# A change to a kernel

A Trainium2 kernel in raw Bass. Each change is traced through the code before it is run; then its result is given, and at the end why.

## The inputs

From the reference program:

~~~python
D_MODEL = 1024
BATCH = 1
SEQ = 256
DEPTH = 2
MEM_LEN = 256
EPS = 1e-6
SB_HEADS = 8
SB_HEAD_DIM = 64
SB_WIDTH = SB_HEADS * SB_HEAD_DIM
SB_BLOCK = 128
GLA_HEADS = 4
GLA_DK = 64
GLA_DV = 128
GLA_KW = GLA_HEADS * GLA_DK
GLA_VW = GLA_HEADS * GLA_DV
GLA_GATE_RANK = 16
GLA_GATE_TAU = 16.0
GLA_CHUNK = 64
CA_HEADS = 4
CA_HEAD_DIM = 128
CA_WIDTH = CA_HEADS * CA_HEAD_DIM
N_BRANCH = 3
IN_SPLITS = (SB_WIDTH, SB_WIDTH, SB_WIDTH, GLA_KW, GLA_KW, GLA_VW, GLA_GATE_RANK, GLA_VW, CA_WIDTH, N_BRANCH * D_MODEL)
IN_WIDTH = 3 * SB_WIDTH + 2 * GLA_KW + 2 * GLA_VW + GLA_GATE_RANK + CA_WIDTH + N_BRANCH * D_MODEL
D_FF = 2816
N_EXPERTS = 8
TOP_K = 2
D_FF_EXPERT = 3584
N_DENSE = (DEPTH + 1) // 2
N_MOE = DEPTH // 2
kernel_name = 'hybrid_sb_gla_memxattn_moe_trunk'
_drawn_inputs = setup_inputs
def setup_inputs(seed: int = 0) -> dict:
    key = jax.random.key(seed)
    ks = jax.random.split(key, 24)
    f32 = jnp.float32
    L = DEPTH
    def nrm(k, shape, fan_in):
        return jax.random.normal(k, shape, f32) * (fan_in ** -0.5)
    def gain(k, shape):
        return 1.0 + 0.1 * jax.random.normal(k, shape, f32)
    return {
        'x': jax.random.normal(ks[0], (BATCH, SEQ, D_MODEL), f32),
        'mem': jax.random.normal(ks[1], (BATCH, MEM_LEN, D_MODEL), f32),
        'mix_norm_g': gain(ks[2], (L, D_MODEL)),
        'w_in': nrm(ks[3], (L, D_MODEL, IN_WIDTH), D_MODEL),
        'sb_q_g': gain(ks[4], (L, SB_HEAD_DIM)),
        'sb_k_g': gain(ks[5], (L, SB_HEAD_DIM)),
        'gla_a_up': nrm(ks[6], (L, GLA_GATE_RANK, GLA_KW), GLA_GATE_RANK),
        'gla_a_b': 0.1 * jax.random.normal(ks[7], (L, GLA_KW), f32),
        'gla_o_g': gain(ks[8], (L, GLA_DV)),
        'ca_q_g': gain(ks[9], (L, CA_HEAD_DIM)),
        'ca_k_g': gain(ks[10], (L, CA_HEAD_DIM)),
        'mem_norm_g': gain(ks[11], (L, D_MODEL)),
        'w_mem_kv': nrm(ks[12], (L, D_MODEL, 2 * CA_WIDTH), D_MODEL),
        'w_br_sb': nrm(ks[13], (L, SB_WIDTH, D_MODEL), SB_WIDTH),
        'w_br_gla': nrm(ks[14], (L, GLA_VW, D_MODEL), GLA_VW),
        'w_br_ca': nrm(ks[15], (L, CA_WIDTH, D_MODEL), CA_WIDTH),
        'w_out': nrm(ks[16], (L, D_MODEL, D_MODEL), D_MODEL),
        'ffn_norm_g': gain(ks[17], (L, D_MODEL)),
        'ff_w_gate_up': nrm(ks[18], (N_DENSE, D_MODEL, 2 * D_FF), D_MODEL),
        'ff_w_down': nrm(ks[19], (N_DENSE, D_FF, D_MODEL), D_FF),
        'moe_w_router': nrm(ks[20], (N_MOE, D_MODEL, N_EXPERTS), D_MODEL),
        'moe_w_gate_up': nrm(ks[21], (N_MOE, N_EXPERTS, D_MODEL, 2 * D_FF_EXPERT), D_MODEL),
        'moe_w_down': nrm(ks[22], (N_MOE, N_EXPERTS, D_FF_EXPERT, D_MODEL), D_FF_EXPERT),
    }
def setup_inputs(seed=0):
    import zlib
    import numpy as np
    out = dict(_drawn_inputs(seed))
    spreads = {}
    factors = {'ca_q_g': 2.844}
    for name, (base, spread) in spreads.items():
        noise = np.random.default_rng([zlib.crc32(name.encode()), seed]).standard_normal(out[name].shape)
        drawn = base * np.exp(spread * noise) if base else spread * noise
        out[name] = __import__('jax').numpy.asarray(drawn.astype(out[name].dtype))
    for name, factor in factors.items():
        out[name] = (out[name] * factor).astype(out[name].dtype)
    return out
~~~

## The kernel

This version passes the check below. Parts that the changes do not touch are left out, as marked.

~~~python
from contextlib import ExitStack
import concourse.bass as bass
from concourse import mybir
F32 = mybir.dt.float32
F32R = mybir.dt.float32r
I32 = mybir.dt.int32
U32 = mybir.dt.uint32
ALU = mybir.AluOpType
ACT = mybir.ActivationFunctionType
AX = mybir.AxisListType
P = 128
SEQ, DM, MEM = 256, 1024, 256
NT = SEQ // P
KT = DM // P
LAYERS = 2
EPS = 1e-6
BW = 512
SB_HEADS, SB_DH = 8, 64
GLA_HEADS, GLA_DK, GLA_DV, GLA_CHUNK, GATE_RANK, GATE_TAU = 4, 64, 128, 64, 16, 16.0
CA_HEADS, CA_DH = 4, 128
BRANCHES = 3
D_FF, EXPERTS, D_EXP = 2816, 8, 3584
C_SBQ, C_SBK, C_SBV, C_GQK, C_GV = 0, BW, 2 * BW, 3 * BW, 4 * BW
C_GA = C_GV + GLA_HEADS * GLA_DV
C_GR = C_GA + GATE_RANK
C_CAQ = C_GR + GLA_HEADS * GLA_DV
C_GATE = C_CAQ + CA_HEADS * CA_DH
SLAB = 1024
RAW, SPLIT = 5, 5
AHEAD = SPLIT - 1
CA_DELAY = 6
GROUP = 4
EXP_RAW, EXP_SPLIT = 21, 4
EXP_AHEAD = EXP_SPLIT - 1
FF_BLOCKS = [(c, min(BW, D_FF - c)) for c in range(0, D_FF, BW)]
FF_PARTS = [FF_BLOCKS[:3], FF_BLOCKS[3:]]
FF_KT = 3 * BW // P
STEPS = D_EXP // BW
HT = BW // P
GU = KT * BW // SLAB
EXP_SLABS = STEPS * (2 * GU + HT)
assert EXP_SLABS % EXP_RAW == 0 and EXP_SLABS % EXP_SPLIT == 0
CAP = P
OVER = 3
SLOTS = EXPERTS + OVER
TURNS = 4
BIAS = 32
GAINS = 16 * LAYERS * 9
class Product:
    def __init__(self, name, layer, kind, lhs, slabs, width, banks, taker):
        self.name, self.layer, self.kind, self.lhs = name, layer, kind, lhs
        self.slabs, self.width, self.banks, self.taker = slabs, width, banks, taker
        n = len(slabs)
        if name.startswith("branch") or name == "out":
            sizes = [min(GROUP, n - i) for i in range(0, n, GROUP)]
        elif name == "ff_down":
            sizes = [GROUP] + [1] * (n - 2 * GROUP) + [GROUP]
        else:
            sizes = [1] * n
        self.set_groups(sizes, {i for i, k in enumerate(sizes) if k > 1})
    def set_groups(self, sizes, by_tile):
        self.groups = [range(sum(sizes[:i]), sum(sizes[:i + 1])) for i in range(len(sizes))]
        self.by_tile = by_tile
        self.last_by_tile = len(sizes) - 1 in by_tile
def product_table(w_in, w_mem_kv, w_br, w_out, ff_gu, ff_down, w_router):
    table = []
    def add(name, layer, kind, lhs, slabs, width, banks, taker):
        p = Product(name, layer, kind, lhs, slabs, width, banks, taker)
        p.first = sum(len(q.slabs) for q in table)
        p.end = p.first + len(slabs)
        p.before = [q for q in table if q.banks & banks][-3:]
        p.nth = sum(q.taker == taker for q in table) + 1
        table.append(p)
# ... lines 74 to 76 left out
    def cols(name, layer, w, c, width, lhs, taker, pair=None):
        if pair is None:
            pair = turn[0] % 2
            turn[0] += 1
        v = w.rearrange("(k p) n -> p k n", p=P)[:, :, c:c + width]
        if width < 256:
            slabs = [v]
        else:
            n = SLAB // width
            slabs = [v[:, k:k + n, :] for k in range(0, KT, n)]
        add(name, layer, "cols", lhs, slabs, width, pairs[pair], taker)
    def rows(name, layer, w, r, n, lhs, banks):
        slabs = [w[r + P * k:r + P * (k + 1), :] for k in range(n)]
        add(name, layer, "rows", lhs, slabs, DM, banks, "rows")
# ... lines 91 to 112 left out
def trunk(nc, x_in, mem_in, mix_norm_g, w_in, sb_q_g, sb_k_g, gla_a_up, gla_a_b, gla_o_g, ca_q_g,
# ... lines 114 to 118 left out
    PRE = len(flat)
# ... lines 120 to 122 left out
    with ExitStack() as ctx:
        def sb(name, shape, dt=F32):
            return ctx.enter_context(nc.sbuf_tensor(name, shape, dt))
        def sem(name):
            return ctx.enter_context(nc.semaphore(name))
# ... lines 128 to 160 left out
        r1 = sb("r1", [P, 8192], F32R)
# ... lines 162 to 165 left out
        def view(a, *dims):
            n = 1
            for d in dims:
                n *= d
            v = scr[:, a:a + n]
            names = "abc"[:len(dims)]
            if len(dims) == 1:
                return v
            return v.rearrange(f"p ({' '.join(names)}) -> p {' '.join(names)}",
                               **{k: d for k, d in zip(names[1:], dims[1:])})
# ... lines 176 to 198 left out
        def sm(a, *dims):
            n = 1
            for d in dims:
                n *= d
            v = small[:, a:a + n]
            return v if len(dims) == 1 else v.rearrange("p (a b) -> p a b", b=dims[1])
        E = EXPERTS
# ... lines 206 to 217 left out
        pa = ctx.enter_context(nc.psum_tensor("pa", [P, 4 * BW], F32))
        ps = ctx.enter_context(nc.psum_tensor("ps", [P, 4 * BW], F32))
        raw_ready = [sem(f"raw_ready{i}") for i in range(RAW)]
        hi_ready, lo_ready, slab_used = sem("hi_ready"), sem("lo_ready"), sem("slab_used")
        taken = {"act": sem("act_took"), "dve": sem("dve_took"), "rows": sem("tile_took")}
        tile_done = sem("tile_done")
# ... lines 224 to 247 left out
        sel_ready, gathered, xg_hi, xg_lo, selt_turned, selt_ready = (sem(n) for n in (
            "sel_ready", "gathered", "xg_hi", "xg_lo", "selt_turned", "selt_ready"))
# ... lines 250 to 254 left out
        def raw_slot(j):
            return w_raw[:, j % RAW, :]
        exp_hi, exp_lo = ([w[:, (PRE + n) % SPLIT, :] for n in range(EXP_SPLIT)]
                          for w in (w_hi, w_lo))
        def fresh(slots):
            n = len(exp_slots)
            return [(v, more_ready[n + k], 0) for k, v in enumerate(slots)]
# ... lines 262 to 265 left out
        W_RAW_SLOT = len(exp_slots)
        exp_slots += [(raw_slot(PRE + n), raw_ready[(PRE + n) % RAW],
                       16 * len(range((PRE + n) % RAW, PRE, RAW))) for n in range(RAW)]
        GATES_SLOT = len(exp_slots)
        exp_slots += fresh([gates[:, 0, :], gates[:, 1, :], gain[:, :]])
# ... lines 271 to 278 left out
            def side():
                while waiting:
                    try:
                        next(waiting[0][1])
                        return
                    except StopIteration:
                        waiting.pop(0)
            def finish(name=None):
                while waiting and (name is None or any(n == name for n, _ in waiting)):
                    side()
# ... lines 289 to 310 left out
        def side_names(p):
            return {"mem_k": ["head"], "sb_q": ["head"], "sb_k": ["head"], "ca_q": ["head"],
                    "sb_v": ["sb"], "gla_r": ["gla", "ca"], "ff_up": ["ff"]}.get(p.name, [])
        NORMED = ("mem_k", "sb_q", "sb_k", "ca_q")
# ... lines 315 to 343 left out
        def pause(n):
            for _ in range(n):
                yield
        def after_norm(p):
            return p is first_gate or p.name == "router"
        def nth_of(name, l):
            return [p.nth for p in table if p.name == name and p.layer == l][0]
        def acts_before(p):
            return sum(q.taker == "act" for q in table[:table.index(p)])
        def residual(name, l, t):
            q = [q for q in table if q.name == name and q.layer == l][-1]
            return NT * (q.nth - 1) + t + 1
        def head_number(p):
            return [q for q in table if q.name in NORMED].index(p) + 1
        def head_dim(p):
            return SB_DH if p.name in ("sb_q", "sb_k") else CA_DH
        def hidden_before(p):
            return sum(len(FF_PARTS[i]) for i in range([q for q in table if q.name == "ff_down"]
                                                       .index(p)))
        def hidden_tile(p):
            c = [q for q in table if q.name == "ff_up"].index(p)
            part = [x for x in FF_PARTS if FF_BLOCKS[c] in x][0]
            return (FF_BLOCKS[c][0] - part[0][0]) // P
        @block.sync
        def _(sp):
# ... lines 369 to 379 left out
            def expert_slabs(e, i):
                gate_up = moe_gate_up[0].rearrange("e (k p) n -> e p k n", p=P)
                j = 0
                def load(src, k):
                    nonlocal j
                    dst, ready, _ = exp_slots[j % EXP_RAW]
                    sp.wait_ge(lo_ready, i * EXP_SLABS + (PRE + j - EXP_RAW + 1))
                    if j == W_RAW_SLOT:
                        sp.wait_ge(lo_ready, PRE)
                    if j == GATES_SLOT:
                        sp.wait_ge(norm_done, NT * (3 * LAYERS))
                    if k > 1:
                        dst = dst.rearrange("p (k n) -> p k n", k=k)
                    sp.dma_start(dst, src).then_inc(ready, 16)
                    j += 1
                def cols(c):
                    n = SLAB // BW
                    for k in range(0, KT, n):
                        load(gate_up[bass.ds(e, 1), :, k:k + n, c:c + BW]
                             .rearrange("e p k n -> p (e k) n"), n)
                def rows(s):
                    for k in range(HT * s, HT * (s + 1)):
                        load(moe_down[0][bass.ds(e, 1), P * k:P * (k + 1), :]
                             .rearrange("e p n -> p (e n)"), 1)
                for s in range(STEPS):
                    cols(BW * s)
                    cols(D_EXP + BW * s)
                    if s > 0:
                        rows(s - 1)
                rows(STEPS - 1)
            sp.wait_ge(merge_step, NT * BRANCHES * LAYERS)
            with sp.Fori(0, EXPERTS) as e:
# ... lines 412 to 426 left out
            def link(ins):
                nonlocal steps
                steps += 1
                ins.then_inc(pool_step, 1)
                pool.wait_ge(pool_step, steps)
            gain_order = [g[l] for l in range(LAYERS) for g in (mem_norm_g, mix_norm_g, ffn_norm_g)]
            def load_gain(k):
                if k > 0:
                    pool.wait_ge(norm_done, NT * k)
                pool.dma_start(gain[:, :], gain_order[k].rearrange("(o d) -> o d", o=1)
                               .broadcast_to([P, DM])).then_inc(gain_loaded, 16)
            def start():
                load_gain(0)
                link(pool.memset(half[:, :], -0.5))
                link(pool.memset(ident[:, :], 0.0))
                pool.affine_select(out=ident[:, :], in_=ident[:, :], compare_op=ALU.not_equal,
                                   fill=1.0, base=0, pattern=[[-1, P]], channel_multiplier=1)\
                    .then_inc(consts, 1)
                pool.wait_ge(consts, 1)
                inverse_root()
                load_gain(1)
# ... lines 448 to 475 left out
            def inverse_root():
                nonlocal norms
                for t in range(NT):
                    norms += 1
                    pool.wait_ge(norm_ms, norms)
                    pool.tensor_tensor(nrstd[:, t:t + 1], nms[:, t:t + 1], half[:, 0:1], ALU.pow)\
                        .then_inc(norm_rs, 1)
                    pool.wait_ge(norm_rs, norms)
            def memory(l):
                inverse_root()
                load_gain(3 * l + 1)
                yield
                yield
            def x_norm(l):
                inverse_root()
                if l == 0:
                    mixer_constants()
                load_gain(3 * l + 2)
            def x_turn(l):
                yield
                yield
            def ffn_norm(l):
                inverse_root()
                if l + 1 < LAYERS:
                    load_gain(3 * l + 3)
                    pool.wait_ge(turn_ready, NT * TURNS * (l + 1))
                    pool.dma_start(hn[:, :, :], memory_in).then_inc(mem_reloaded, 16)
            def product(p, side, finish):
                for _ in p.slabs:
                    side()
                if p.name in NORMED:
                    finish("head")
                    head_norm(NT * BW // head_dim(p), hrs, hms)
            heads = 0
            def head_norm(n, dst, src):
                nonlocal heads
                heads += 1
                pool.wait_ge(head_ms, heads)
                pool.tensor_tensor(dst[:, 0:n], src[:, 0:n], half[:, 0:n], ALU.pow)\
                    .then_inc(head_rs, 1)
                pool.wait_ge(head_rs, heads)
            def head_work():
                yield
                yield
                yield
# ... lines 521 to 567 left out
            def ca_work(l):
                for _ in range(CA_DELAY + 7):
                    yield
            def ff_work():
                yield
            def side_work(p):
                l = p.layer
                for name in side_names(p):
                    yield name, (head_work() if name == "head" else sb_work(l) if name == "sb"
                                 else gla_work(l) if name == "gla" else ca_work(l) if name == "ca"
                                 else ff_work())
# ... lines 579 to 592 left out
        def _(act):
            steps = 0
            def link(ins):
                nonlocal steps
                steps += 1
                ins.then_inc(act_step, 1)
                act.wait_ge(act_step, steps)
            def split(s):
                act.wait_ge(raw_ready[s % RAW], 16 * (s // RAW + 1))
                if s >= SPLIT:
                    act.wait_ge(slab_used, s - SPLIT + 1)
                n = sizes[s]
                act.activation(w_hi[:, s % SPLIT, 0:n], raw_slot(s)[:, 0:n], ACT.Copy)\
                    .then_inc(hi_ready, 1)
            done = 0
            def splits_until(n):
                nonlocal done
                while done < min(n, PRE):
                    split(done)
                    done += 1
            visits = 0
            def visit():
                nonlocal visits
                visits += 1
                act.wait_ge(side_ready, visits)
                return visits
            def square(src, t):
                act.activation(gates[:, t, :], src[:, t, :], ACT.Square, accum_out=nms[:, t:t + 1])\
                    .then_inc(norm_sq, 1)
            turns = 0
            def turned(dst, banks, t):
                nonlocal turns
                turns += 1
                act.wait_ge(turn_ready, turns)
                act.activation(dst[:, 0, :, t * P:(t + 1) * P],
                               banks[:, t * DM:(t + 1) * DM].rearrange("p (k t) -> p k t", k=KT),
                               ACT.Copy).then_inc(turn_hi, 1)
            def start():
                for t in range(NT):
                    act.wait_ge(first_tile[t], 16)
                    square(hn, t)
                splits_until(2)
                for t in range(NT):
                    turned(xt0, ps, t)
            def memory(l):
                act.wait_ge(mem_reloaded, 16)
                for t in range(NT):
                    square(hn, t)
                yield
                for t in range(NT):
                    turned(xt0, ps, t)
                yield
            def x_norm(l):
                if l == 0:
                    act.wait_ge(x_loaded, 16)
                for t in range(NT):
                    if l > 0:
                        act.wait_ge(taken["rows"], residual("ff_down", l - 1, t))
                    square(xs, t)
            def x_turn(l):
                yield
                for t in range(NT):
                    turned(xt1, ps, t)
                yield
            def ffn_norm(l):
                last = l == LAYERS - 1
                if not last:
                    turned(xt0, ps, 0)
                act.wait_ge(taken["rows"], residual("out", l, 1))
                square(xs, 1)
                if last:
                    for t in range(NT):
                        turned(xt0, ps, t)
            def edge(p, at):
                if (p.name, at) == ("branch2", "two_used"):
                    turned(xt0, ps, 0)
                elif (p.name, at) == ("out", "first") or (p is first_gate and at == "first"):
                    turned(xt0, ps, 1)
                elif (p.name, at) == ("out", "tile0"):
                    act.wait_ge(taken["rows"], residual("out", p.layer, 0))
                    square(xs, 0)
            def bank(p, t):
                b = min(p.banks)
                return pa[:, (b + t) * BW:(b + t) * BW + p.width]
            gate_use = 0
            table_set = None
            def product(p, side, finish):
# ... lines 680 to 683 left out
                if p.taker != "act":
                    return
                act.wait_ge(slab_used, p.end)
                l = p.layer
                if p.name in NORMED:
# ... lines 689 to 715 left out
            def head_work():
                yield
                yield
                visit()
                yield
            def exp_ln_table():
                nonlocal table_set
                if table_set != "natural_log_exp_and_others":
                    table_set = "natural_log_exp_and_others"
                    act.preload_act_table_set(table_set)
# ... lines 726 to 756 left out
                act.activation(einvT.rearrange("p a b -> p (a b)"), ps[:, 0:BW], ACT.Exp, scale=-1.0)
                act.activation(erev.rearrange("p a b -> p (a b)"), ps[:, BW:2 * BW], ACT.Exp)\
                    .then_inc(gla_exp, 1)
                yield
                visit()
                yield
                yield
                visit()
                act.wait_ge(gla_zero, l + 1)
                for r in (0, GLA_CHUNK):
                    ins = act.activation(
                        scT[r:r + GLA_CHUNK, :, r:r + GLA_CHUNK],
                        ps[r:r + GLA_CHUNK, 2 * BW:4 * BW].rearrange("p (a i) -> p a i", a=8)
                        [:, :, r:r + GLA_CHUNK], ACT.Copy)
                ins.then_inc(gla_sc, 1)
                yield
                yield
                visit()
                for par in range(2):
                    src = ps[:, par * BW:(par + 1) * BW].rearrange("p (b t d) -> p t b d", b=2, t=NT)
                    for dst, func in ((go, ACT.Copy), (sq[:, :, :], ACT.Square)):
                        d = dst.rearrange("p t (b h d) -> p t b h d", b=2, h=2)[:, :, :, par, :]
                        ins = act.activation(d, src, func)
                ins.then_inc(gla_o, 1)
                yield
                yield
                yield
                visit()
                for t in range(NT):
                    act.activation(ot[1][:, 0, :, t * P:(t + 1) * P],
                                   ps[:, t * BW:(t + 1) * BW].rearrange("p (h t) -> p h t", h=4),
                                   ACT.Copy, scale=head_gains[:, l, 2:3]).then_inc(gla_hi, 1)
                yield
            def ca_work(l):
                yield from pause(CA_DELAY)
                exp_ln_table()
                visit()
                act.wait_ge(ca_max, l + 1)
                for a in range(NT * CA_HEADS):
                    if a == CA_HEADS:
                        yield
                    ins = act.activation(probs[:, a, :], ps[:, a * MEM:(a + 1) * MEM], ACT.Exp,
                                         bias=ms[:, a:a + 1], scale=CA_DH ** -0.5,
                                         accum_out=rstd[:, a:a + 1])
                ins.then_inc(ca_exp, 1)
                yield
                yield
                yield
                visit()
                act.activation(pT[:, 0, :, :].rearrange("p h t -> p (h t)"), ps[:, 0:2 * BW],
                               ACT.Copy).then_inc(ca_pt, 1)
                yield
                yield
                visit()
                act.activation(ot[0][:, 0, :, :].rearrange("p h t -> p (h t)"), ps[:, 0:2 * BW],
                               ACT.Copy).then_inc(ca_hi, 1)
                yield
            blocks = 0
            def ff_work(width, k0):
                nonlocal blocks
                blocks += 1
                visit()
                n = width // P
                for t in range(NT):
                    act.activation(ht[:, 0, k0:k0 + n, t * P:(t + 1) * P],
                                   ps[:, t * BW:t * BW + width].rearrange("p (k t) -> p k t", k=n),
                                   ACT.Copy).then_inc(ff_hi, 1)
                yield
            def side_work(p):
                l = p.layer
                for name in side_names(p):
                    yield name, (head_work() if name == "head" else sb_work(l) if name == "sb"
                                 else gla_work(l) if name == "gla" else ca_work(l) if name == "ca"
                                 else ff_work(p.width, hidden_tile(p)))
            in_order(side_work, product, {"start": start, "memory": memory, "x_norm": x_norm,
                                          "x_turn": x_turn, "ffn_tokens": ffn_norm})
            act.preload_act_table_set("exp_and_others")
            act.wait_ge(slab_used, PRE)
            for t in range(NT):
                act.activation(th[:, 0, t, :], hn[:, t, :], ACT.Copy).then_inc(r_hi, 1)
            act.wait_ge(r_assign, 1)
            act.activation(wd, wd, ACT.Exp).then_inc(r_wd, 1)
            act.wait_ge(gathered, 1)
            act.activation(xg[:, 0, :, :].rearrange("p k c -> p (k c)"), ps[:, DM:2 * DM], ACT.Copy)\
                .then_inc(xg_hi, 1)
            act.preload_act_table_set("silu_and_others")
            act.wait_ge(r_table, 1)
            slots = act.value_load(slot_i[0:1, 0:1], min_val=EXPERTS, max_val=SLOTS)
            with act.Fori(0, slots) as i:
                at = i * EXP_SLABS
                j = 0
                def expert_split(n):
                    nonlocal j
                    while j < min(n, EXP_SLABS):
                        s = PRE + j
                        src, ready, before = exp_slots[j % EXP_RAW]
                        act.wait_ge(ready, i * (16 * EXP_SLABS // EXP_RAW)
                                    + (before + 16 * (j // EXP_RAW + 1)))
                        act.wait_ge(slab_used, at + (s - EXP_SPLIT + 1))
                        act.activation(exp_hi[j % EXP_SPLIT], src, ACT.Copy)\
                            .then_inc(hi_ready, 1)
                        j += 1
                expert_split(EXP_AHEAD)
                act.wait_ge(slab_used, at + PRE)
                act.wait_ge(y_cleared, 1)
                act.activation(ysp[:, 0, :], ps[:, 0:DM], ACT.Copy).then_inc(y_hi, 1)
                used = 0
                for s in range(STEPS + 1):
                    if s < STEPS:
                        for _ in range(GU):
                            used += 1
                            expert_split(used + EXP_AHEAD)
                        act.wait_ge(slab_used, at + (PRE + used))
                        if s > 0:
                            act.wait_ge(e_h, i * STEPS + s)
                        act.activation(hs, pa[:, 0:BW], ACT.Silu).then_inc(e_silu, 1)
                    if s == 0:
                        act.wait_ge(selt_turned, i + 1)
                        act.activation(selT, pa[:, 2 * BW:2 * BW + SEQ], ACT.Copy)\
                            .then_inc(selt_ready, 1)
                    else:
                        act.wait_ge(e_turned, i * STEPS + s)
                        act.activation(hts[buf[s - 1]][:, 0, :, :].rearrange("p k c -> p (k c)"),
                                       pa[:, 3 * BW:4 * BW], ACT.Copy).then_inc(e_hi, 1)
                    if s < STEPS:
                        for _ in range(GU):
                            used += 1
                            expert_split(used + EXP_AHEAD)
                    if s == STEPS - 1:
                        act.wait_ge(gathered, i * 2 + 3)
                        act.activation(xg[:, 0, :, :].rearrange("p k c -> p (k c)"),
                                       ps[:, DM:2 * DM], ACT.Copy).then_inc(xg_hi, 1)
                    if s > 0:
                        for _ in range(HT):
                            used += 1
                            expert_split(used + EXP_AHEAD)
            act.wait_ge(slab_used, slots * EXP_SLABS + PRE)
            act.activation(ysp[:, 0, :], ps[:, 0:DM], ACT.Copy).then_inc(y_hi, 1)
        @block.vector
        def _(dve):
            steps = 0
            def link(ins):
                nonlocal steps
                steps += 1
                ins.then_inc(dve_step, 1)
                dve.wait_ge(dve_step, steps)
            done = 0
            def splits_until(n):
                nonlocal done
                while done < min(n, PRE):
                    s, w = done, sizes[done]
                    dve.wait_ge(hi_ready, s + 1)
                    dve.tensor_tensor(w_lo[:, s % SPLIT, 0:w], raw_slot(s)[:, 0:w],
                                      w_hi[:, s % SPLIT, 0:w].bitcast(F32), ALU.subtract)\
                        .then_inc(lo_ready, 1)
                    done += 1
            visits = 0
            def visit():
                nonlocal visits
                visits += 1
                dve.wait_ge(side_ready, visits)
            norms = 0
            def mean_square(t):
                dve.wait_ge(norm_sq, norms + t + 1)
                dve.tensor_scalar(nms[:, t:t + 1], nms[:, t:t + 1], 1.0 / DM, EPS, ALU.mult,
                                  ALU.add).then_inc(norm_ms, 1)
            def normalise(src, t):
                nonlocal norms
                dve.wait_ge(norm_rs, norms + t + 1)
                dve.wait_ge(gain_loaded, 16 * (norms // NT + 1))
                dve.scalar_tensor_tensor(out=hn[:, t, :], in0=src[:, t, :], scalar=nrstd[:, t:t + 1],
                                         in1=gain[:, :], op0=ALU.mult, op1=ALU.mult)\
                    .then_inc(norm_done, 1)
                if t == NT - 1:
                    norms += NT
            turns = 0
            def turned(dst, banks, t):
                nonlocal turns
                turns += 1
                dve.wait_ge(turn_hi, turns)
                dve.tensor_tensor(
                    dst[:, 1, :, t * P:(t + 1) * P],
                    banks[:, t * DM:(t + 1) * DM].rearrange("p (k t) -> p k t", k=KT),
                    dst[:, 0, :, t * P:(t + 1) * P].bitcast(F32), ALU.subtract)\
                    .then_inc(turn_lo, 1)
                if banks is ps and t == NT - 1:
                    dve.wait_ge(turn_lo, turns)
                    dve.sem_inc(side_free, 1)
            def start():
                for t in range(NT):
                    dve.wait_ge(first_tile[t], 16)
                    mean_square(t)
                    normalise(hn, t)
                splits_until(2)
                for t in range(NT):
                    turned(xt0, ps, t)
            def memory(l):
                dve.wait_ge(mem_reloaded, 16)
                for t in range(NT):
                    mean_square(t)
                for t in range(NT):
                    normalise(hn, t)
                yield
                for t in range(NT):
                    turned(xt0, ps, t)
                yield
            def x_norm(l):
                if l == 0:
                    dve.wait_ge(x_loaded, 16)
                for t in range(NT):
                    mean_square(t)
                dve.wait_ge(turn_ready, turns)
                for t in range(NT):
                    normalise(xs, t)
            def x_turn(l):
                yield
                for t in range(NT):
                    turned(xt1, ps, t)
                yield
            def ffn_norm(l):
                last = l == LAYERS - 1
                if not last:
                    turned(xt0, ps, 0)
                mean_square(1)
                normalise(xs, 1)
                if last:
                    for t in range(NT):
                        turned(xt0, ps, t)
            def edge(p, at):
                if (p.name, at) == ("branch2", "two_used"):
                    turned(xt0, ps, 0)
                elif (p.name, at) == ("out", "first") or (p is first_gate and at == "first"):
                    turned(xt0, ps, 1)
                elif (p.name, at) == ("out", "tile0"):
                    mean_square(0)
                    normalise(xs, 0)
            tiles_done = 0
            def take(p, t):
                nonlocal tiles_done
                if t == 0:
                    tiles_done += 1
                    dve.wait_ge(tile_done, tiles_done)
                else:
                    dve.wait_ge(slab_used, p.end)
                count = NT * (p.nth - 1) + t + 1
                if p.name in ("out", "ff_down"):
                    dve.tensor_tensor(xs[:, t, :], pa[:, t * DM:(t + 1) * DM], xs[:, t, :], ALU.add)\
                        .then_inc(taken["rows"], 1)
                    dve.wait_ge(taken["rows"], count)
                    return
                b = int(p.name[-1])
                dve.wait_ge(taken["act"], acts_before(p))
                dst = hn if b == 0 else gates
                dve.tensor_tensor(dst[:, t, :], pa[:, t * DM:(t + 1) * DM], gates[:, t, :], ALU.mult)\
                    .then_inc(taken["rows"], 1)
                dve.wait_ge(taken["rows"], count)
                if b == 0:
                    dve.sem_inc(merge_step, 1)
                else:
                    dve.tensor_tensor(hn[:, t, :], hn[:, t, :], gates[:, t, :], ALU.add)\
                        .then_inc(merge_step, 1)
                    dve.wait_ge(merge_step, NT * (BRANCHES * p.layer + b) + t + 1)
            def product(p, side, finish):
# ... lines 1020 to 1024 left out
                if p.taker != "dve":
                    return
                dve.wait_ge(slab_used, p.end)
                if p.name == "ff_up":
                    b = min(p.banks)
# ... lines 1030 to 1047 left out
            def mean_squares(n, dh, ms):
                nonlocal heads
                heads += 1
                for t in range(NT):
                    ins = dve.tensor_reduce(ms[:, t * n:(t + 1) * n],
                                            sq[:, t, :].rearrange("p (h d) -> p h d", h=n),
                                            AX.X, ALU.add)
                    link(ins)
                dve.tensor_scalar(ms[:, 0:NT * n], ms[:, 0:NT * n], 1.0 / dh, EPS, ALU.mult,
                                  ALU.add).then_inc(head_ms, 1)
# ... lines 1058 to 1230 left out
            def side_work(p):
                l = p.layer
                for name in side_names(p):
                    yield name, (head_work(p) if name == "head" else sb_work(l) if name == "sb"
                                 else gla_work(l) if name == "gla" else ca_work(l) if name == "ca"
                                 else ff_work(p.width, hidden_tile(p)))
# ... lines 1237 to 1298 left out
            def output_lo(n):
                dve.wait_ge(y_hi, n)
                dve.tensor_tensor(ysp[:, 1, :], ps[:, 0:DM], ysp[:, 0, :].bitcast(F32),
                                  ALU.subtract).then_inc(y_lo, 1)
            def add_slot(i):
                dve.wait_ge(scattered, i + 1)
                for t in range(NT):
                    q = (1 - t) * DM
                    dve.scalar_tensor_tensor(out=xs[:, t, :], in0=ps[:, q:q + DM],
                                             scalar=slot_comb[:, t, bass.ds(i, 1)],
                                             in1=xs[:, t, :], op0=ALU.mult, op1=ALU.add)\
                        .then_inc(added, 1)
            with dve.Fori(0, slots) as i:
                at = i * EXP_SLABS
                j = 0
                def expert_split(n):
                    nonlocal j
                    while j < min(n, EXP_SLABS):
                        s = PRE + j
                        dve.wait_ge(hi_ready, at + (s + 1))
                        dve.tensor_tensor(exp_lo[j % EXP_SPLIT], exp_slots[j % EXP_RAW][0],
                                          exp_hi[j % EXP_SPLIT].bitcast(F32), ALU.subtract)\
                            .then_inc(lo_ready, 1)
                        j += 1
                expert_split(EXP_AHEAD)
                output_lo(i + 1)
                used = 0
                for s in range(STEPS + 1):
                    if s < STEPS:
                        for _ in range(GU):
                            used += 1
                            expert_split(used + EXP_AHEAD)
                    if s > 0:
                        dve.wait_ge(e_hi, i * STEPS + s)
                        v = hts[buf[s - 1]][:, :, :, :].rearrange("p s k c -> p s (k c)")
                        dve.tensor_tensor(v[:, 1, :], pa[:, 3 * BW:4 * BW],
                                          v[:, 0, :].bitcast(F32), ALU.subtract).then_inc(e_lo, 1)
                    else:
                        add_slot(i)
                    if s < STEPS:
                        for _ in range(GU):
                            used += 1
                            expert_split(used + EXP_AHEAD)
                        dve.wait_ge(slab_used, at + (PRE + used))
                        dve.wait_ge(e_silu, i * STEPS + (s + 1))
                        if s > 0:
                            dve.wait_ge(e_turned, i * STEPS + s)
                        dve.tensor_tensor(hb, pa[:, BW:2 * BW], hs, ALU.mult).then_inc(e_h, 1)
                    if s == 1:
# ... lines 1348 to 1352 left out
                    if s > 0:
                        for _ in range(HT):
                            used += 1
                            expert_split(used + EXP_AHEAD)
                dve.wait_ge(gathered, i * 2 + 4)
                dve.tensor_copy(xg[:, 1, :, :].rearrange("p k c -> p (k c)"), ps[:, DM:2 * DM])\
# ... lines 1359 to 1362 left out
        def _(pe):
            frees = 0
            def enter():
                nonlocal frees
                if frees:
                    pe.wait_ge(side_free, frees)
                frees += 1
            lhs_of = {"xt0": xt0, "xt1": xt1, "ot0": ot[0], "ot1": ot[1], "ht": ht}
            norms = turns = ffs = 0
            def turn_tokens(normed, banks, t):
                nonlocal norms, turns
                if banks is ps and t == 0:
                    enter()
                if normed:
                    norms += 1
                    pe.wait_ge(norm_done, norms)
                for k in range(KT):
                    ins = pe.transpose(banks[:, t * DM + k * P:t * DM + (k + 1) * P],
                                       hn[:, t, k * P:(k + 1) * P], ident[:, :])
                ins.then_inc(turn_ready, 1)
                turns += 1
            def start():
                pe.wait_ge(consts, 1)
                for t in range(NT):
                    turn_tokens(True, ps, t)
            def memory(l):
                yield
                for t in range(NT):
                    turn_tokens(True, ps, t)
                yield
            def x_norm(l):
                pass
            def x_turn(l):
                yield
                for t in range(NT):
                    turn_tokens(True, ps, t)
                yield
            def ffn_norm(l):
                turn_tokens(True, ps, 0)
                if l == LAYERS - 1:
                    turn_tokens(True, ps, 1)
            def merged_turn(l, t):
                pe.wait_ge(merge_step, NT * (BRANCHES * (l + 1) - 1) + t + 1)
                turn_tokens(False, ps, t)
            def passes(dst, hi, lo, m_hi, m_lo, first, last):
                pe.matmul(dst, hi, m_hi, start=first, stop=False)
                pe.matmul(dst, hi, m_lo, start=False, stop=False)
                return pe.matmul(dst, lo, m_hi, start=False, stop=last)
            def product(p, side, finish):
# ... lines 1412 to 1457 left out
                for g, group in enumerate(p.groups):
                    if g not in p.by_tile:
                        if g == 0:
                            ready(range(NT))
                        multiply(group[0], range(NT)).then_inc(slab_used, 1)
                        side()
                        continue
                    for t in range(NT):
                        if g == 0:
                            ready([t])
                        for i, n in enumerate(group):
                            ins = multiply(n, [t])
                            last = n == group[-1]
                            if t == NT - 1:
                                ins.then_inc(slab_used, 1)
                            elif last and p.kind == "rows" and g == len(p.groups) - 1:
                                ins.then_inc(tile_done, 1)
# ... lines 1475 to 1499 left out
            def mm(dst, a, b, start, stop):
                return pe.matmul(dst, a, b, start=start, stop=stop, skip_group_check=True)
# ... lines 1502 to 1634 left out
                        for h in range(CA_HEADS):
                            at = m * 2 * BW + h * SEQ + t * P
                            ins = pe.transpose(ps[:, at:at + P],
                                               probs[:, t * CA_HEADS + h, m * P:(m + 1) * P],
                                               ident[:, :])
                ins.then_inc(side_ready, 1)
                yield
                yield
                enter()
                pe.wait_ge(ca_pt, l + 1)
                pe.wait_ge(ca_ptv, l + 1)
                for h in range(CA_HEADS):
                    for m in range(NT):
                        ins = mm(ps[:, h * SEQ:(h + 1) * SEQ], cv[:, m, h * CA_DH:(h + 1) * CA_DH],
                                 pT[:, m, h, :], h % 2 == 0 and m == 0, m == NT - 1)
                ins.then_inc(side_ready, 1)
                yield
            def ff_work(width):
                nonlocal ffs
                ffs += 1
                enter()
                pe.wait_ge(ff_h, ffs)
                for t in range(NT):
                    for a in range(width // P):
                        ins = pe.transpose(ps[:, t * BW + a * P:t * BW + (a + 1) * P],
                                           sq[:, t, a * P:(a + 1) * P], ident[:, :])
                ins.then_inc(side_ready, 1)
                yield
            def side_work(p):
                l = p.layer
                for name in side_names(p):
                    yield name, (head_work() if name == "head" else sb_work(l) if name == "sb"
                                 else gla_work(l) if name == "gla" else ca_work(l) if name == "ca"
                                 else ff_work(p.width))
            in_order(side_work, product, {"start": start, "memory": memory, "x_norm": x_norm,
                                          "x_turn": x_turn, "ffn_tokens": ffn_norm})
            enter()
            pe.wait_ge(taken["dve"], table[-1].nth)
            for t in range(NT):
                ins = pe.transpose(ps[:, t * E:(t + 1) * E], logitT[:, t * P:(t + 1) * P],
                                   ident[0:E, 0:E])
            ins.then_inc(side_ready, 1)
            enter()
            pe.wait_ge(r_assign, 1)
            mm(ps[:, 0:E], utri[:, :], assign[:, 0, :], True, True)
            mm(ps[:, E:2 * E], ones[:, :], assign[:, 0, :], False, False)
            mm(ps[:, E:2 * E], utri[:, :], assign[:, 1, :], False, True)
            mm(ps[:, 2 * E:3 * E], ones[:, :], assign[:, 0, :], False, False)
            mm(ps[:, 2 * E:3 * E], ones[:, :], assign[:, 1, :], False, True).then_inc(side_ready, 1)
            def gather(n, h, banks=ps):
                pe.wait_ge(sel_ready, n * NT + NT)
                for k in range(KT):
                    for t in range(NT):
                        ins = mm(banks[:, DM + k * P:DM + (k + 1) * P],
                                 th[:, h, t, k * P:(k + 1) * P], sel[:, t, :],
                                 k % 4 == 0 and t == 0, t == NT - 1)
                ins.then_inc(gathered, 1)
            def scatter(n):
                pe.wait_ge(selt_ready, n + 1)
                pe.wait_ge(y_lo, n + 1)
                for t in range(NT):
                    for c in range(2):
                        for h in range(2):
                            dst = (1 - t) * DM + c * BW
                            ins = mm(ps[:, dst:dst + BW], selT[:, t * P:(t + 1) * P],
                                     ysp[:, h, c * BW:(c + 1) * BW], h == 0, h == 1)
                ins.then_inc(scattered, 1)
            pe.wait_ge(r_hi, NT)
            gather(0, 0)
            pe.wait_ge(r_lo, NT)
            gather(0, 1, pa)
            pe.wait_ge(r_table, 1)
            slots = pe.value_load(slot_i[0:1, 0:1], min_val=EXPERTS, max_val=SLOTS)
            with pe.Fori(0, slots) as i:
                at = i * EXP_SLABS
                j = 0
                def block_of(bank):
                    nonlocal j
                    n = SLAB // BW
                    for q in range(GU):
                        s = PRE + j
                        pe.wait_ge(lo_ready, at + (s + 1))
                        for kk in range(n):
                            k = q * n + kk
                            cols = slice(kk * BW, (kk + 1) * BW)
                            ins = passes(pa[:, bank * BW:(bank + 1) * BW], xg[:, 0, k, :],
                                         xg[:, 1, k, :], exp_hi[j % EXP_SPLIT][:, cols],
                                         exp_lo[j % EXP_SPLIT][:, cols], k == 0, k == KT - 1)
                        ins.then_inc(slab_used, 1)
                        j += 1
                def down(s):
                    nonlocal j
                    pe.wait_ge(e_lo, i * STEPS + (s + 1))
                    for k in range(HT):
                        q = PRE + j
                        pe.wait_ge(lo_ready, at + (q + 1))
                        for c in range(0, DM, BW):
                            ins = passes(ps[:, c:c + BW], hts[buf[s]][:, 0, k, :],
                                         hts[buf[s]][:, 1, k, :],
                                         exp_hi[j % EXP_SPLIT][:, c:c + BW],
                                         exp_lo[j % EXP_SPLIT][:, c:c + BW], s == 0 and k == 0,
                                         s == STEPS - 1 and k == HT - 1)
                        ins.then_inc(slab_used, 1)
                        j += 1
                for s in range(STEPS + 1):
                    if s == 0:
                        pe.wait_ge(xg_hi, i + 1)
                        pe.wait_ge(xg_lo, i + 1)
                    if s < STEPS:
                        if s > 0:
                            pe.wait_ge(e_silu, i * STEPS + s)
                        block_of(0)
                    if s == 0:
                        scatter(i)
                        for t in range(NT):
                            ins = pe.transpose(pa[:, 2 * BW + t * P:2 * BW + (t + 1) * P],
                                               sel[:, t, :].bitcast(F32), ident[:, :])
                        ins.then_inc(selt_turned, 1)
                    else:
                        pe.wait_ge(e_h, i * STEPS + s)
                        if s > 1:
                            pe.wait_ge(e_lo, i * STEPS + (s - 1))
                        for a in range(HT):
                            ins = pe.transpose(pa[:, 3 * BW + a * P:3 * BW + (a + 1) * P],
                                               hb[:, a * P:(a + 1) * P], ident[:, :])
                        ins.then_inc(e_turned, 1)
                    if s < STEPS:
                        block_of(1)
                    if s == 1:
                        pe.wait_ge(added, i * NT + NT)
                    if s == STEPS - 1:
                        gather(i + 1, 0)
                    if s == STEPS:
                        pe.wait_ge(xg_hi, i + 2)
                        gather(i + 1, 1)
                    if s > 0:
                        down(s - 1)
            scatter(slots)
_INS = ["x", "mem", "mix_norm_g", "w_in", "sb_q_g", "sb_k_g", "gla_a_up", "gla_a_b", "gla_o_g",
        "ca_q_g", "ca_k_g", "mem_norm_g", "w_mem_kv", "w_br_sb", "w_br_gla", "w_br_ca", "w_out",
        "ffn_norm_g", "ff_w_gate_up", "ff_w_down", "moe_w_router", "moe_w_gate_up", "moe_w_down"]
def kernel(**inputs):
    import numpy as np
    from concourse import bacc
    from concourse.bass_utils import run_bass_kernel_spmd
    nc = bacc.Bacc("TRN2", target_bir_lowering=False, num_devices=1)
    arrays, args = {}, []
    for name in _INS:
        a = np.ascontiguousarray(inputs[name])
        arrays[f"in_{name}"] = a
        args.append(nc.dram_tensor(f"in_{name}", a.shape, mybir.dt.from_np(a.dtype),
                                   kind="ExternalInput").ap())
    out = nc.dram_tensor("out", [1, SEQ, DM], F32, kind="ExternalOutput").ap()
    trunk(nc, *args, out)
    return run_bass_kernel_spmd(nc, [arrays], core_ids=[0]).results[0]["out"]
~~~

## The check

Each version is built for the chip and then run in the instruction-level simulator with its race detector on. The run must end, and the outputs must be finite and agree with the reference within bounds. A version can fail by a data race, a semaphore race, a deadlock, NaN or inf, wrong values, a read of memory that it has not written, or a refusal by the build. The simulator fills memory that was never written with NaN and refuses most reads of bytes that still belong to an earlier tile.

## Change 1, to the kernel above

~~~diff
--- before.py
+++ after.py
@@ -1762,7 +1762,7 @@
                         block_of(1)
                     if s == 1:
                         pe.wait_ge(added, i * NT + NT)
-                    if s == STEPS - 1:
+                    if s == 2:
                         gather(i + 1, 0)
                     if s == STEPS:
                         pe.wait_ge(xg_hi, i + 2)
~~~

### Trace

1. The diff has one hunk, in the tensor engine's expert loop. `if s == STEPS - 1:` above `gather(i + 1, 0)` becomes `if s == 2:`. It moves 16 matmuls that read `th[:, 0]` and `sel`, write `ps[:, DM:2 * DM]` (banks 2 and 3 of `ps`), wait on `sel_ready` and increment `gathered`. The consumers of `gathered` in the other engines are unchanged.

2. Constants: STEPS = 3584 / 512 = 7, GU = 8 * 512 / 1024 = 4, HT = 4, EXP_SLABS = 7 * 12 = 84, EXP_SPLIT = 4, EXP_AHEAD = 3. The gather moves from s = 6 to s = 2.

3. Could the wait on `sel_ready` hang? For i = 0 the gather waits for 1 * 2 + 2 = 4. The vector block has `if s == 1:` with its body left out (lines 1348 to 1352), so the writer of the next `sel` is not printed and no finding rests on it. If it sits there, it follows `dve.wait_ge(slab_used, at + (PRE + used))` for s = 1, which the tensor engine meets before s = 2. No cycle appears in the printed lines.

4. Are banks 2 and 3 of `ps` free at s = 2? `scatter(i)` writes them at s = 0, and `add_slot(i)` reads `ps[:, DM:2 * DM]` for t = 0. The tensor engine runs `pe.wait_ge(added, i * NT + NT)` at s = 1, so both reads are complete before s = 2. From s = 2 to s = 6 only `down` writes `ps`, at `ps[:, c:c + BW]` with c = 0 or 512, which is banks 0 and 1. The gathered data survives, and this place closes on the `added` wait.

5. The second gather at s = 7 still follows `pe.wait_ge(xg_hi, i + 2)`, so it does not overwrite banks that the scalar engine is reading. The order of increments on `gathered` is unchanged: 2i + 3, then 2i + 4. The vector engine's final copy into `xg[:, 1]` waits for 2i + 4, which the tensor engine posts at s = 7, after its last `block_of`. The Trainium skill's TensorE page states that matmuls start and complete in program order, so that copy remains ordered.

6. The scalar engine at s = 6 runs `act.wait_ge(gathered, i * 2 + 3)` and then writes `xg[:, 0, :, :]`. Before the change, that increment followed `block_of(1)` of s = 6 in tensor program order, so it showed that the last reads of the old `xg[:, 0]` were over. Now 2i + 3 is reached at s = 2. Does another wait on the scalar engine cover `block_of(1)` at s = 6?

7. Slab count on the scalar engine: s = 0 uses 8, and s = 1 to 5 use 12 each, giving 68. At s = 6 the first block brings `used` to 72 and the second to 76. `block_of(1)` at s = 6 therefore uses j = 72, 73, 74, 75, and its last matmuls raise `slab_used` to at + PRE + 76.

8. Waits before the write: `act.wait_ge(slab_used, at + (PRE + used))` with used = 72 covers only `block_of(0)`. `e_turned` at i * 7 + 6 is posted before `block_of(1)`. The last `expert_split(76 + 3)` reaches j = 78 and waits for `slab_used` at + PRE + 78 - 4 + 1 = at + PRE + 75. That covers j = 72 to 74 and leaves j = 75 open. The cap `min(n, EXP_SLABS)` is 84 and changes nothing.

9. Does the `ready` wait for slot 78 % 21 = 15 help? Its load waits on `lo_ready` at PRE + 78 - 21 + 1 = PRE + 58, far below 75. It gives no order against slab 75's matmuls.

10. Slab j = 75 has k = 6 and 7, and `passes` reads `xg[:, 0, k, :]` twice per k, as `hi` against `m_hi` and against `m_lo`. The scalar copy writes all of `xg[:, 0]`, including k = 6 and 7. Nothing orders these reads before that write. After `slab_used` reaches at + PRE + 75, the scalar engine has one 1024-wide copy left, while the tensor engine has six 512-column matmuls to run. The two can overlap in time too.

11. Weighing: the PSUM contents and the semaphore counts hold in the printed lines. The lost order between slab 75's reads of `xg[:, 0]` and the scalar engine's write is present in every slot, from i = 0. Wrong values could follow if the overlap falls badly, but the unordered SBUF access comes first. The forecast is a data race on `xg`.

Verdict before the run: it fails with a data race (chance of passing: 4 in 100).

### Result

The version failed with a data race.

~~~text
RaceCondition: Single-core race (core 0)
WRITE(r1) without proper synchronization with prior op READ(r1) which is PE instruction #3897, but this WRITE is only synchronized with PE instructions through #3895.
Prior Instruction I-10366 :  PE Matmult out=[dt.float32@pa_set+512:[[2048, 128], [1, 512]]] in=[dt.float32r@w_lo_set+2048:[[5120, 128], [1, 512]], dt.float32r@r1_set+768:[[8192, 128], [1, 128]]] start_tensor_calc=False stop_tensor_calc=False tile_size=(128, 128) tile_position=(0, 0) 
Current Instruction I-3722 : ACT Activation wait:S[gathered]>=R[Activation_tmp_3719] out=[dt.float32r@r1_set:[[8192, 128], [1, 1024]]] in=[dt.float32@ps_set+1024:[[2048, 128], [1, 1024]], 0, 1, 0] func=ActivationFunctionType.Copy  update:S[xg_hi]++1
~~~

## Trying a fix

Steps 6 to 10 found this race. Read #3897 (I-10366), `r1` offset 768, is `xg[:, 0]` at k = 6 in slab 75; write I-3722 covers offsets 0 to 1023, synchronized only through #3895. The write needs `slab_used` at + PRE + 76.

~~~diff
--- before.py
+++ after.py
@@ -884,4 +884,5 @@
                             expert_split(used + EXP_AHEAD)
                     if s == STEPS - 1:
+                        act.wait_ge(slab_used, at + (PRE + used))
                         act.wait_ge(gathered, i * 2 + 3)
                         act.activation(xg[:, 0, :, :].rearrange("p k c -> p (k c)"),
~~~

At that line `used` is 76, so the new wait covers slab 75's last matmul and every earlier read of `xg[:, 0]`. It should not hang: slabs up to 78 are already split, and the tensor engine waits for the new `xg_hi` only at s = 7. Later `slab_used` increments follow the counted ones in tensor order. The gather stays at s = 2. The remaining risk is the unprinted writer of `sel`. Chance of passing: 91 in 100.

The patched version passed the check.

The run confirms the added `slab_used` wait and the early gather together; the patched version was not run on a chip. The patch cures the fault: at + PRE + 76 covers the reads that were left open. It keeps `if s == 2:` and gives up only an `xg` copy that could start before `block_of(1)` at s = 6 ends. The printed lines show no second place: the copy into `xg[:, 1]` waits for 2i + 4, posted at s = 7.

## Why change 1 failed

The rule comes from the code: the scalar engine may overwrite `xg[:, 0]` only after the last `block_of(1)` has read it. In the passing kernel `gather(i + 1, 0)` followed that block, so the wait on `gathered` protected those reads too. A chip is exposed as well: the Trainium skill's overview calls the engines independent and unsynced concurrent access to the same memory a real hazard. No run shows which values a chip would return.

The trace in hindsight. Step 8 decided it, by showing that the highest `slab_used` the scalar engine waits for before the write is one slab short; step 10 named the reads that the message reports. Step 3 touched left-out lines, the writer of `sel`, and rested nothing on them. Its doubt about a hang is settled in the simulator: the patched version keeps the gather at s = 2 and passes, as does the placement in `ps` that step 4 closed. The trace named no second fault.

To carry over. When an instruction that signals a semaphore moves earlier on its engine, list the reads and writes that the signal used to cover and no longer does, and recount whether the waiter's remaining waits reach the last of those that conflict with what the waiter does next.
